# A change to a kernel

A Trainium2 kernel in raw Bass. Each change is traced through the code before it is run; then its result is given, and at the end why.

## The inputs

From the reference program:

~~~python
D_MODEL = 1024
BATCH = 1
SEQ = 512
DEPTH = 2
GROUP_WIDTH = 256
MIX_WIDTH = 4 * GROUP_WIDTH
Q_BLOCK = 128
EPS = 1e-6
D_FF = 2816
A_HEADS = 4
A_HEAD_DIM = 64
IDX_HEADS = 8
IDX_DIM = 32
TOPK_MAX = 256
REL_BUCKETS = 32
REL_MAX_DIST = 128
B_HEADS = 4
B_KEY_DIM = 32
B_VAL_DIM = 64
B_GATE_RANK = 16
B_GATE_TAU = 16.0
B_CHUNK = 64
C_CHANNELS = 256
C_KERNEL = 31
D_HEADS = 4
D_Q_RANK = 256
D_KV_RANK = 128
D_NOPE = 64
D_ROPE = 32
D_V = 64
D_QK = D_NOPE + D_ROPE
ROPE_THETA = 10000.0
IN_WIDTHS = (
    A_HEADS * A_HEAD_DIM, A_HEADS * A_HEAD_DIM, A_HEADS * A_HEAD_DIM,
    IDX_HEADS * IDX_DIM, IDX_DIM, IDX_HEADS,
    B_HEADS * B_KEY_DIM, B_HEADS * B_KEY_DIM, B_HEADS * B_VAL_DIM,
    B_GATE_RANK, B_HEADS * B_VAL_DIM,
    2 * C_CHANNELS,
    D_Q_RANK, D_KV_RANK, D_ROPE,
)
IN_WIDTH = sum(IN_WIDTHS)
N_EVEN = (DEPTH + 1) // 2
N_ODD = DEPTH // 2
HEAD_DIM = 64
ATT_HEADS = D_MODEL // (2 * HEAD_DIM)
ATT_WIDTH = ATT_HEADS * HEAD_DIM
ATT_BLOCK = 128
def setup_inputs(seed=0):
    out = dict(first_inputs(seed))
    for name, value in second_inputs(seed + 1).items():
        if name != "x":
            out[name + "_2"] = value
    return out
def setup_inputs(seed=0):
    import zlib
    import numpy as np
    out = dict(_drawn_inputs(seed))
    spreads = {}
    factors = {'a_q_norm': 6.361,
     'a_k_norm': 6.045,
     'd_qa_norm': 6.422,
     'd_kva_norm': 2.993,
     'd_q_norm': 6.984,
     'd_k_norm': 7.126,
     's5_a_re_2': 200.0,
     'rg_conv_b_2': 4.158,
     'rg_b_r_2': 64.0,
     'rg_b_i_2': 42.476,
     's5_a_im_2': 56.68,
     's5_log_dt_2': 60.368,
     's5_b_re_2': 64.0,
     's5_b_im_2': 64.0,
     's5_c_re_2': 64.0,
     's5_c_im_2': 64.0}
    for name, (base, spread) in spreads.items():
        noise = np.random.default_rng([zlib.crc32(name.encode()), seed]).standard_normal(out[name].shape)
        drawn = base * np.exp(spread * noise) if base else spread * noise
        out[name] = __import__('jax').numpy.asarray(drawn.astype(out[name].dtype))
    for name, factor in factors.items():
        out[name] = (out[name] * factor).astype(out[name].dtype)
    return out
~~~

## The kernel

This version passes the check below. Parts that the changes do not touch are left out, as marked.

~~~python
import math
from itertools import count
import numpy as np
import concourse.bass as bass
from concourse import mybir
from contextlib import ExitStack
F32 = mybir.dt.float32
F32R = mybir.dt.float32r
I32 = mybir.dt.int32
ALU = mybir.AluOpType
ACT = mybir.ActivationFunctionType
AX = mybir.AxisListType
P = 128
SEQ = 512
TB = SEQ // P
D = 1024
KD = D // P
# ... lines 18 to 29 left out
D_HEADS, D_NOPE, D_ROPE, D_V = 4, 64, 32, 64
# ... lines 31 to 38 left out
BIAS_N = 640
# ... lines 40 to 45 left out
def shape_constants():
# ... lines 47 to 57 left out
    half = D_ROPE // 2
    r96 = np.zeros((P, D_QK), f)
    for i in range(half):
        r96[D_NOPE + half + i, D_NOPE + i] = -1
        r96[D_NOPE + i, D_NOPE + half + i] = 1
# ... lines 63 to 77 left out
    fr = (f(10000.0) ** (-np.arange(half, dtype=f) / f(half))).astype(f)
# ... lines 79 to 81 left out
    for o in (D_NOPE, D_NOPE + half):
        c96[o:o + half], s96[o:o + half] = np.cos(ang), np.sin(ang)
# ... lines 84 to 159 left out
    if _label == "aq0":
        Z_SEQ.append(("iw",))
    for _ in range(Z_IDX[_u]):
        Z_SEQ.append(("idx",) + _left.pop(0))
Z_SEQ.append(("tok",))
assert not _left
Z_POS = {t[2]: n for n, t in enumerate(Z_SEQ) if t[0] == "z"}
NZ = len(Z_SEQ)
NIDX = len(IDX_UNITS)
E_BLOCKS = [("u", 1536), ("u", 1792), ("q", 0), ("q", 256), ("k", 512), ("k", 768), ("v", 1024), ("v", 1280)]
E_AFTER = {1: [("cd",)], 3: [("wv", 0), ("wv", 1)], 4: [("wv", 2), ("wv", 3), ("kt",)], 5: [("v", 0), ("ang",)],
           6: [("v", 1), ("sv", 0), ("tab",)], 7: [("v", 2), ("sv", 1)], 8: [("v", 3), ("sv", 2), ("sg", 0)],
           9: [("sv", 3), ("sg", 1)], 10: [("y", 0), ("sg", 2)], 11: [("y", 1), ("sg", 3)],
           12: [("y", 2), ("rot", 0), ("rot", 1)], 13: [("y", 3), ("rot", 2), ("rot", 3)],
           14: [("rot", 4), ("rot", 5)], 15: [("rot", 6), ("rot", 7)]}
E_SEQ = []
for _b, (_n, _c) in enumerate(E_BLOCKS):
    for _c in range(2):
        E_SEQ.append(("z", _b, _c, _n, 2 * (_b % 2) + _c))
        E_SEQ += E_AFTER.get(2 * _b + _c, [])
E_Z = [t for t in E_SEQ if t[0] == "z"]
# ... lines 181 to 188 stand in the diff
class Stage:
    def __init__(self, before, loads, result, ffn):
        self.loads, self.result, self.is_ffn = loads, result, ffn
        self.units, self.splits, self.results, self.ffns, self.slots = before
    def after(self):
        n = len(self.loads)
        return (self.units + n, self.splits + 1, self.results + self.result, self.ffns + self.is_ffn,
                [self.slots[q] + sum(l for m, l in enumerate(self.loads) if self.slot(m) == q) for q in range(SLOTS)])
    def slot(self, n):
        return (self.units + n) % SLOTS
    def loaded(self, n):
        q = self.slot(n)
        return 16 * (self.slots[q] + sum(l for m, l in enumerate(self.loads[:n + 1]) if self.slot(m) == q))
    def last_in(self, slots):
        return self.units + max(n for n in range(len(self.loads)) if self.slot(n) in slots) + 1
STAGES, _before = {}, (0, 0, 0, 0, [0] * SLOTS)
for _n in [(_k, _l) for _l in range(DEPTH) for _k in ("ffn1", "in", "out", "ffn2")] + [
        ("out", "even"), ("ffn", "even"), ("in", "odd"), ("out", "odd"), ("ffn", "odd")]:
    _ffn = _n[0].startswith("ffn")
    _loads = Z_LOADS if _n[0] == "in" and _n[1] != "odd" else [1] * (UNITS if _ffn else 2 * KD if _n[0] == "in" else KD)
    STAGES[_n] = Stage(_before, _loads, _n[0] != "in", _ffn)
# ... lines 210 to 222 left out
DOWN_BANKS = (0, 2, 4, 5, 6, 7, 1, 3)
MEAN_BANK = 4
MEAN_M = DOWN_BANKS.index(MEAN_BANK)
FIN_BANKS = (0, 2, 5, 4)
IN_BANKS = (0, 2, 1, 3)
Z_STAGES = [STAGES["in", _l] for _l in range(DEPTH)]
E_HALF = [(STAGES["out", "even"].slot(0) // 2 + _b) % 2 for _b in range(len(E_BLOCKS) + 2)]
Y_HYB, Y_EVEN, Y_ODD = [4, 5, 2, 3, 6, 7, 0, 1], [4, 5, 6, 7, 0, 1, 2, 3], list(range(KD))
# ... lines 231 to 241 left out
def program(nc, I, out):
    ctx = ExitStack()
    with ctx:
# ... lines 245 to 278 left out
        xn_lo = over("xn_lo", [P, KD, SEQ], "xn")
        xn_hi = over("xn_hi", [P, KD, SEQ], "hpad")
# ... lines 281 to 293 left out
        def T(n):
            return arena[:, n, :]
# ... lines 296 to 369 left out
        o_xc, o_r, o_i, o_gel = 9, 17, 25, 33
        o_fac = [C(n) for n in ("lnmult", "cos96", "sin96", "chunkmask")]
# ... lines 372 to 394 left out
        u_lo = sem("u_lo")
        unit_ps = sem("unit_ps")
        xn_hi_ready = sem("xn_hi_ready")
        xn_lo_ready = sem("xn_lo_ready")
# ... lines 399 to 509 left out
        oz_sb = sem("oz_sb")
        cv = sem("cv")
        og_ps = sem("og_ps")
        og_sb = sem("og_sb")
# ... lines 514 to 518 left out
        o_sqrt = sem("o_sqrt")
        o_gx = sem("o_gx")
        o_b = sem("o_b")
        o_h = sem("o_h")
        y_lru = sem("y_lru")
# ... lines 524 to 530 left out
        def sp_unit(sp, st, n, used=None):
# ... lines 532 to 581 left out
        def sp_out(sp, st, used, w, order):
            d = w.rearrange("(j p) n -> p j n", p=P)
            for n, k in enumerate(order):
# ... lines 585 to 663 left out
        def _(e):
# ... lines 665 to 695 left out
            st = STAGES["in", "odd"]
# ... lines 697 to 704 left out
            sp_out(sp, STAGES["out", "odd"], None, I["od_w_out_2"][0], Y_ODD)
            sp_ffn(sp, STAGES["ffn", "odd"], I["ffn_w_gate_2"][1], I["ffn_w_up_2"][1], I["ffn_w_down_2"][1])
# ... lines 707 to 727 left out
        def down_bank(m):
            return pb[DOWN_BANKS[m]][:, :]
# ... lines 730 to 735 left out
        def pe_ffn(pe, st, n, order=tuple(range(KD))):
            f, u0 = st.ffns, st.units
            def up_unit(bank, m):
                pe.e.wait_ge(u_lo.h, u0 + m + 1)
                for k in range(KD):
                    mm = split_product(pb[bank][:, :], st.slot(m), k, xn_hi[:, k, :], xn_lo[:, k, :], k == 0, k == KD - 1)
                mm.then_inc(unit_ps.h, 1)
            pe.e.wait_ge(u_lo.h, u0 + 2)
            if n < 3 * DEPTH:
                pe.e.wait_ge(x_ready.h, n * KD + (2 if n else KD))
            for j, k in enumerate(order):
                pe.e.wait_ge(xn_lo_ready.h, st.splits * KD + j + 1)
                for m in range(2):
                    mm = split_product(pb[2 * m][:, :], st.slot(m), k, xn_hi[:, k, :], xn_lo[:, k, :], j == 0, j == KD - 1)
# ... lines 750 to 756 left out
            with pe.e.Fori(0, NF // 2 - 1) as i:
                for c in range(2):
                    pair = f * NF + 2 * i + c
                    for g, (bank, taken, start) in enumerate(((c, g_scaled, 0), (2 + c, h_full, h_full.start))):
                        m = 4 + 2 * c + g
                        pe.e.wait_ge(u_lo.h, u0 + SLOTS * i + (m + 1))
                        pe.e.wait_ge(taken.h, pair + (start + 1))
                        for k in range(KD):
                            mm = split_product(pb[bank][:, :], st.slot(m), k, xn_hi[:, k, :], xn_lo[:, k, :], k == 0, k == KD - 1)
                        mm.then_inc(unit_ps.h, 1)
            u0 += 2 * NF
            pe.e.wait_ge(u_lo.h, u0 + 1)
            pe.e.wait_ge(h_lo_ready.h, f * NF + 1)
            for m in (2, 3, 4, 5, 0, 1, 6, 7):
                if m in (0, 6):
                    pe.e.wait_ge(g_scaled.h, (f + 1) * NF - (m == 0))
                if m in (1, 7):
                    pe.e.wait_ge(h_full.h, h_full.start + (f + 1) * NF - (m == 1))
                mm = split_product(down_bank(m), st.slot(2 * NF), m, h_hi[:, 0, :], h_lo[:, 0, :], True, False)
            mm.then_inc(unit_ps.h, 1)
            for k in range(1, SLOTS):
                pe.e.wait_ge(u_lo.h, u0 + k + 1)
                pe.e.wait_ge(h_lo_ready.h, f * NF + k + 1)
                down_unit(st.slot(2 * NF + k), h_hi[:, k, :], h_lo[:, k, :], False)
            with pe.e.Fori(0, NF // SLOTS - 1) as i:
                for q in range(SLOTS):
                    pe.e.wait_ge(u_lo.h, u0 + SLOTS * i + (SLOTS + q + 1))
                    pe.e.wait_ge(h_lo_ready.h, f * NF + SLOTS * i + (SLOTS + q + 1))
                    hi, lo = [t[:, bass.ds(SLOTS * i + (SLOTS + q), 1), :].rearrange("p a c -> p (a c)") for t in (h_hi, h_lo)]
                    down_unit(st.slot(2 * NF + q), hi, lo, False)
            for k in range(NF // SLOTS * SLOTS, NF):
                pe.e.wait_ge(u_lo.h, u0 + k + 1)
                pe.e.wait_ge(h_lo_ready.h, f * NF + k + 1)
                down_unit(st.slot(2 * NF + k), h_hi[:, k, :], h_lo[:, k, :], k == NF - 1)
        def pe_out(pe, st, order, free):
            for n, k in enumerate(order):
                pe.e.wait_ge(u_lo.h, st.units + n + 1)
                pe.e.wait_ge(xn_lo_ready.h, st.splits * KD + n + 1)
                if n:
                    down_unit(st.slot(n), xn_hi[:, k, :], xn_lo[:, k, :], n == KD - 1)
                else:
                    for m in (0, 1, 6, 7, 2, 4, 5, 3):
                        free(pe, m)
                        mm = split_product(down_bank(m), st.slot(0), m, xn_hi[:, k, :], xn_lo[:, k, :], True, False)
                    mm.then_inc(unit_ps.h, 1)
        def pe_z(pe, st):
            ni = 0
            for n, t in enumerate(Z_SEQ):
                bank = pb[n % 4]
                if n >= 4 and t[0] != "tok":
                    pe.e.wait_ge(z_sb.h, z_sb.by(pe.l, n - 3))
                if t[0] == "idx":
                    _, tb, h = t
                    if ni == 0:
                        pe.e.wait_ge(z_sb.h, z_sb.by(pe.l, Z_POS["ik"] + 1))
                    r = 32 * (h % 4)
                    N = (tb + 1) * P
                    nc.tensor.matmul(bank[:, 0:N], T(t_iq[h // 4])[r:r + 32, tb * P:(tb + 1) * P],
                                     T(t_ik)[r:r + 32, 0:N], start=True, stop=True).then_inc(idx_ps.h, 1)
                    ni += 1
                elif t[0] == "iw":
                    pe.e.wait_ge(z_sb.h, z_sb.by(pe.l, Z_POS["misc"] + 1))
                    r = slice(32, 32 + IDX_HEADS)
                    for tb in range(TB):
                        mm = nc.tensor.transpose(bank[:, 8 * tb:8 * tb + 8], T(t_iw)[r, tb * P:(tb + 1) * P], ident[r, r])
                    mm.then_inc(z_ps.h, 1)
                elif t[0] == "z":
                    _, u, label = t
                    M = MISC_W if label == "misc" else P
                    if u == 0:
                        pe.e.wait_ge(u_lo.h, st.units + 2)
                        for k in range(KD):
                            pe.e.wait_ge(xn_lo_ready.h, st.splits * KD + k + 1)
                            for m in range(2):
                                mm = split_product(pb[m][:, :], st.slot(m), k, z_hi[:, k, :], xn_lo[:, k, :], k == 0, k == KD - 1)
# ... lines 832 to 835 left out
                    pe.e.wait_ge(u_lo.h, st.units + u + 1)
                    for k in range(KD):
                        mm = split_product(bank[0:M, :], st.slot(u), k, z_hi[:, k, :], xn_lo[:, k, :], k == 0, k == KD - 1, M)
# ... lines 839 to 843 left out
                else:
                    pe.e.wait_ge(mn_ln.h, mn_ln.by(pe.l, 6))
                    for q in range(Z_TOK):
                        u = len(Z_LABELS) + q
                        pe.e.wait_ge(u_lo.h, st.units + u + 1)
                        wh, wl = [w[:, st.slot(u), :, :].rearrange("p k c -> p (k c)").rearrange("p (k c) -> p k c", k=2)
                                  for w in (w_hi, w_lo)]
                        for r in range(2):
                            k = 2 * q + r
                            for tb in range(TB):
# ... lines 854 to 857 left out
                                mm = nc.tensor.matmul(o, xn_lo[:, k, cols], wh[:, r, :], start=False, stop=(k == KD - 1))
# ... lines 859 to 1181 left out
        def pe_odd(pe):
            st = STAGES["in", "odd"]
            for n in range(2 * KD):
                if n == 0:
                    pe.e.wait_ge(u_lo.h, st.units + 2)
                    for k in range(KD):
                        pe.e.wait_ge(xn_lo_ready.h, st.splits * KD + k + 1)
                        for m in range(2):
                            mm = split_product(pb[2 * m][:, :], st.slot(m), k, xn_hi[:, k, :], xn_lo[:, k, :], k == 0, k == KD - 1)
# ... lines 1191 to 1196 left out
                pe.e.wait_ge(u_lo.h, st.units + n + 1)
                if n >= 4:
                    pe.e.wait_ge(oz_sb.h, n - 3)
                elif n == 2:
                    pe.e.wait_ge(x_ready.h, X1 + 2 * KD)
                for k in range(KD):
                    mm = split_product(pb[IN_BANKS[n % 4]][:, :], st.slot(n), k, xn_hi[:, k, :], xn_lo[:, k, :], k == 0, k == KD - 1)
                mm.then_inc(unit_ps.h, 1)
                if n in GATES_AT:
                    b = GATES_AT[n]
                    pe.e.wait_ge(cv.h, LRU_TAPS * (2 * b + 2))
                    if b:
                        pe.e.wait_ge(og_sb.h, 4 * b)
                    for g in range(2):
                        pe.e.wait_ge(w_in_sem[g].h, 16 * (DMA_ODD[g] + 1))
                        for m in (2 * b, 2 * b + 1):
                            for k in range(2):
                                mm = nc.tensor.matmul(pb[4 + 2 * g + m % 2][:, :], o_w[g][:, 2 * b + k, (m % 2) * P:(m % 2 + 1) * P],
                                                      T(o_xc + 2 * b + k), start=(k == 0), stop=(k == 1))
                            mm.then_inc(og_ps.h, 1)
            pe.e.wait_ge(og_sb.h, 2 * KD)
        @block.tensor
        def _(e):
# ... lines 1220 to 1223 left out
            half = BIAS_N // 2
            for q in range(2):
                nc.tensor.matmul(pb[6 + q][0:A_HEADS, 0:half], relb[0:33, :], C("onehot")[0:33, q * half:(q + 1) * half],
# ... lines 1227 to 1242 left out
            pe.e.wait_ge(pro_sb.h, 2 + 4)
            pe.e.wait_ge(bias_dma.h, 32)
            pe.e.wait_ge(norm_ln.h, turn(0) + 1)
            for h in range(A_HEADS):
                nc.tensor.matmul(pb[4 + h][:, :], C("flip"), arena[:, 8 + h, :], start=True, stop=True).then_inc(pro_ps.h, 1)
            for l in range(DEPTH):
                pe.l = l
                pe_ffn(pe, STAGES["ffn1", l], l * 3)
                pe_mean(pe, turn(l * 3 + 1))
                pe_z(pe, STAGES["in", l])
                pe_mixers(pe)
                pe_attention(pe, HYB_UNITS, HYB)
                pe_out(pe, STAGES["out", l], Y_HYB, att_free)
                pe_ffn(pe, STAGES["ffn2", l], l * 3 + 2, AFTER_OUT)
            pe.l = DEPTH
            n = 3 * DEPTH
            pe_mean(pe, turn(n))
            pe_even(pe, n)
            pe_attention(pe, E_UNITS, EVEN)
            pe_out(pe, STAGES["out", "even"], Y_EVEN, att_free)
            pe_mean(pe, post_turn(0), 0)
# ... lines 1264 to 1270 stand in the diff
            for n in range(2 * TB):
                q, tb = n // TB, n % TB
                pe.e.wait_ge(x_ready.h, X1 + 3 * KD + 4 * (q + 1))
                if n >= 4:
                    pe.e.wait_ge(fin_sb.h, n - 3)
                for k in range(4):
                    mm = nc.tensor.transpose(pb[FIN_BANKS[n % 4]][:, k * P:(k + 1) * P], x[:, 4 * q + k, tb * P:(tb + 1) * P], ident)
                mm.then_inc(fin_ps.h, 1)
        LN_EXP = "natural_log_exp_and_others"
        def act_squares(act, n):
            nc.scalar.preload_act_table_set(LN_EXP)
            for k in range(KD):
                act.e.wait_ge(x_ready.h, n * KD + (k + 1))
                nc.scalar.activation(T(SQ + k), x[:, k, :], ACT.Square).then_inc(sq_done.h, 1)
        def act_norm(act, n, st=None):
            act_squares(act, n)
            act.e.wait_ge(norm_ps.h, turn(n) + 1)
            nc.scalar.activation(T(RT), pb[MEAN_BANK][:, :], ACT.Ln, bias=C("eps")).then_inc(norm_ln.h, 1)
            act.e.wait_ge(norm_ln.h, turn(n) + 1)
            nc.scalar.activation(T(RT), T(RT), ACT.Exp, scale=-0.5).then_inc(norm_r.h, 1)
            if st:
                for k in range(KD):
# ... lines 1293 to 1295 left out
                    nc.scalar.activation(chunk_hi(st, k), xn[:, k, :], ACT.Copy).then_inc(xn_hi_ready.h, 1)
        def act_late_norm(act, n, st, g, order=tuple(range(KD))):
            if n == 0:
                act_units(act, st, 0, 2)
            else:
                for j, k in enumerate(order):
# ... lines 1302 to 1304 left out
                    nc.scalar.activation(xn_hi[:, k, :], x[:, k, :], ACT.Identity, scale=g(k)).then_inc(xn_hi_ready.h, 1)
                    nc.scalar.activation(T(SQ + j), x[:, k, :], ACT.Square).then_inc(sq_done.h, 1)
                act_units(act, st, 2, 4)
# ... lines 1308 to 1312 left out
            if n == 0:
                for k in range(KD):
                    nc.scalar.activation(xn_hi[:, k, :], x[:, k, :], ACT.Identity, scale=g(k)).then_inc(xn_hi_ready.h, 1)
# ... lines 1316 to 1318 left out
                act_units(act, st, 2, 4)
            nc.scalar.preload_act_table(ACT.Silu if st.is_ffn else ACT.Gelu_apprx_tanh)
        def chunk_hi(st, k):
            return (z_hi if st in Z_STAGES else xn_hi)[:, k, :]
        def split_unit(slot):
            nc.scalar.activation(w_hi[:, slot, :, :].rearrange("p k c -> p (k c)"), wunit[:, slot, :], ACT.Copy).then_inc(u_hi.h, 1)
        def act_ffn(act, st, then=None):
# ... lines 1326 to 1345 left out
            act_units(act, st, m + (NF - SLOTS) // SLOTS * SLOTS, UNITS)
            if then:
                act_units(act, then, 0, 2)
# ... lines 1349 to 1364 left out
        def act_z(act, st):
# ... lines 1366 to 1368 left out
            act_units(act, st, 2, 3)
            for n, t in enumerate(Z_SEQ):
# ... lines 1371 to 1383 left out
                elif t[0] == "z":
# ... lines 1385 to 1398 left out
                    act_units(act, st, u + 3, u + 4)
# ... lines 1400 to 1408 left out
                else:
                    act_units(act, st, NZU - 1, NZU)
# ... lines 1411 to 1476 left out
        def act_attention(act, units, ytile, st, order, mixed, then, first=None):
            U = len(units)
            for i in range(U + 6):
# ... lines 1480 to 1501 left out
                if u >= 0 and u % 8 == 7:
                    act.e.wait_ge(att_y.h, att_y.by(act.l, u // 8 + 1))
                    o = pb[5][:, :]
                    nc.scalar.activation(xn_hi[:, ytile(u // 8), :], o, ACT.Copy).then_inc(xn_hi_ready.h, 1)
                    nc.scalar.activation(y[:, ytile(u // 8), :], o, ACT.Copy).then_inc(y_att.h, 1)
                if 6 <= i < 10:
                    mixed(act, i - 6)
                    k = order[i - 6]
                    nc.scalar.activation(xn_hi[:, k, :], y[:, k, :], ACT.Copy).then_inc(xn_hi_ready.h, 1)
                if 12 <= i < 12 + SLOTS:
                    act_units(act, st, i - 12, i - 11)
            act_units(act, st, SLOTS, KD)
            if then:
                act_units(act, then, 0, 2)
        def act_units(act, st, a, b):
            for n in range(a, b):
                act.e.wait_ge(u_in[st.slot(n)].h, st.loaded(n))
                split_unit(st.slot(n))
# ... lines 1520 to 1527 left out
        def act_even(act):
# ... lines 1529 to 1546 left out
            for t in E_SEQ:
# ... lines 1548 to 1595 left out
                elif t[0] == "y":
# ... lines 1597 to 1600 left out
                    nc.scalar.activation(s5_yt[i % 2], pb[7][:, :], ACT.Gelu_apprx_tanh).then_inc(s5_gelu.h, 1)
# ... lines 1602 to 1608 left out
        def act_post(act, m, st):
            nc.scalar.preload_act_table_set(LN_EXP)
            for k in range(KD):
                if k < KD - 1:
                    act.e.wait_ge(down_ps.h, st.results * (KD - 1) + k + 1)
# ... lines 1614 to 1617 left out
            nc.scalar.activation(T(RT2), pb[MEAN_BANK][:, :], ACT.Ln, bias=C("eps")).then_inc(norm_ln.h, 1)
            act.e.wait_ge(norm_ln.h, post_turn(m) + 1)
            nc.scalar.activation(T(RT2), T(RT2), ACT.Exp, scale=-0.5).then_inc(norm_r.h, 1)
        def act_gates(act, b):
            for g in range(2):
                for m in (2 * b, 2 * b + 1):
                    act.e.wait_ge(og_ps.h, 4 * b + 2 * g + m % 2 + 1)
                    bcol = R2["rg_b_i_2" if g else "rg_b_r_2"] + m
                    nc.scalar.activation(T((o_i if g else o_r) + m), pb[4 + 2 * g + m % 2][:, :], ACT.Sigmoid,
                                         bias=col2[:, bcol:bcol + 1]).then_inc(og_sb.h, 1)
        def act_decay(act, half):
            act.e.wait_ge(og_sb.h, 2 * KD // 2 * (half + 1))
            act.e.wait_ge(sp_step.h, SP_STEPS)
            ks = range(LRU_HALF * half, LRU_HALF * (half + 1))
            for k in ks:
                if half:
                    act.e.wait_ge(o_b.h, k - LRU_HALF + 1)
                nc.scalar.activation(o_fac[k % LRU_HALF], T(o_r + k), ACT.Tanh, scale=spc[:, 7, k:k + 1]).then_inc(o_th.h, 1)
            for k in ks:
                act.e.wait_ge(o_th.h, k + 1)
                nc.scalar.activation(T(o_r + k), T(o_r + k), ACT.Exp, scale=spc[:, 7, k:k + 1]).then_inc(o_a.h, 1)
        def act_sqrt(act, half):
# ... lines 1640 to 1645 stand in the diff
            for n in range(2 * KD):
# ... lines 1647 to 1665 stand in the diff
        @block.scalar
        def _(e):
            act = Eng(e)
            e.sem_inc(sg_ready.h, sg_ready.start)
            act.e.wait_ge(rows_zero.h, 1)
            for i, n in enumerate(R1):
                e.dma_start(rows[R1[n]:R1[n] + 2 * KD, 0, :],
                            I[n].rearrange("l (k p) -> (l k) p", p=P)).then_inc(rows_in.h, 16)
            for l in range(DEPTH):
                for n, c in LAYER_ROWS:
                    r = l * NRL + RL[n]
                    w = I[n].shape[1]
                    if w == 64:
                        for q in range(2):
                            e.dma_start(rows[r:r + 1, 1, q * 64:(q + 1) * 64], I[n][l:l + 1, :]).then_inc(rows_in.h, 16)
                    elif w == D_QK:
                        e.dma_start(rows[r:r + 1, 1, 0:w], I[n][l:l + 1, :]).then_inc(rows_in.h, 16)
                    else:
                        e.dma_start(rows[r:r + c, 1, :], I[n][l].rearrange("(k p) -> k p", p=P)).then_inc(rows_in.h, 16)
                if l == 0:
                    half = BIAS_N // 2
                    bv4 = arena[0:A_HEADS, 20:22, 0:half]
                    for q in range(2):
                        act.e.wait_ge(pro_ps.h, q + 1)
                        nc.scalar.activation(bv4[:, q, :], pb[6 + q][0:A_HEADS, 0:half], ACT.Copy).then_inc(pro_sb.h, 1)
# ... lines 1691 to 1722 left out
            act_ffn(act, STAGES["ffn", "even"], STAGES["in", "odd"])
            act_post(act, 1, STAGES["ffn", "even"])
            act_late_norm(act, n + 2, STAGES["in", "odd"], lambda k: col1[:, R1["norm_mix_pre_2"] + KD + k:R1["norm_mix_pre_2"] + KD + k + 1])
            act_odd(act)
            act_post(act, 2, STAGES["out", "odd"])
            act_late_norm(act, n + 3, STAGES["ffn", "odd"], gain2(1))
            act_ffn(act, STAGES["ffn", "odd"])
            act_post(act, 3, STAGES["ffn", "odd"])
# ... lines 1731 to 1736 left out
        def dve_norm(dve, n, g, st=None):
# ... lines 1738 to 1746 left out
        def late_chunk(dve, st, g, j, k):
            dve.e.wait_ge(xn_hi_ready.h, st.splits * KD + j + 1)
            nc.vector.scalar_tensor_tensor(out=xn_lo[:, k, :], in0=x[:, k, :], scalar=g(k), in1=xn_hi[:, k, :].bitcast(F32),
                                           op0=ALU.mult, op1=ALU.subtract).then_inc(xn_lo_ready.h, 1)
        def split_chunk(dve, st, n, k):
            dve.e.wait_ge(xn_hi_ready.h, st.splits * KD + n + 1)
            nc.vector.tensor_tensor(xn_lo[:, k, :], xn[:, k, :], chunk_hi(st, k).bitcast(F32),
                                    ALU.subtract).then_inc(xn_lo_ready.h, 1)
        def split_rest(slot):
            nc.vector.tensor_tensor(w_lo[:, slot, :, :].rearrange("p k c -> p (k c)"), wunit[:, slot, :],
                                    w_hi[:, slot, :, :].rearrange("p k c -> p (k c)").bitcast(F32),
                                    ALU.subtract).then_inc(u_lo.h, 1)
        def dve_ffn(dve, st, n, then=None):
            f, u0 = st.ffns, st.units
            dve_units(dve, st, 2, 4)
            dve.e.wait_ge(norm_r.h, turn(n) + 1)
            with dve.e.Fori(0, NF // 2) as i:
                for c in range(2):
# ... lines 1765 to 1776 left out
                    nc.vector.tensor_tensor(lo, h, hi.bitcast(F32), ALU.subtract).then_inc(h_lo_ready.h, 1)
# ... lines 1778 to 1784 left out
            dve_units(dve, st, m + (NF - SLOTS) // SLOTS * SLOTS, UNITS)
            if then:
                dve_units(dve, then, 0, 2)
        def dve_results(dve, st, take, then, g, order=tuple(range(KD))):
            for m in range(KD + 2):
                if m < KD:
                    if m < KD - 1:
                        dve.e.wait_ge(down_ps.h, st.results * (KD - 1) + m + 1)
# ... lines 1793 to 1795 left out
                if m >= 2:
                    late_chunk(dve, then, g, m - 2, order[m - 2])
        def dve_take(dve, st, take):
            for m in range(KD):
                if m < KD - 1:
                    dve.e.wait_ge(down_ps.h, st.results * (KD - 1) + m + 1)
# ... lines 1802 to 1804 left out
        def dve_units(dve, st, a, b):
            for n in range(a, b):
                dve.e.wait_ge(u_hi.h, st.units + n + 1)
                split_rest(st.slot(n))
# ... lines 1809 to 1859 left out
        def dve_z_gate(dve):
# ... lines 1861 to 1864 left out
            nc.vector.tensor_tensor(b_la, b_mn, T(t_ab), ALU.subtract).then_inc(g_b.h, 1)
# ... lines 1866 to 1873 left out
            nc.vector.tensor_tensor(chunks(T(t_ab)), end, b, ALU.subtract).then_inc(g_b.h, 1)
            nc.vector.tensor_tensor(chunks(b_la), b, mid, ALU.subtract).then_inc(g_b.h, 1)
# ... lines 1876 to 1889 left out
        def dve_z(dve, st):
            ni = nc_ = nt = 0
            for n in range(2, NZU):
                dve_units(dve, st, n, n + 1)
# ... lines 1894 to 1988 left out
        def dve_attention(dve, units, st, order, then, first=None):
            U = len(units)
            for i in range(U + 2):
# ... lines 1992 to 2013 left out
                if 8 <= i < 12:
                    split_chunk(dve, st, i - 8, order[i - 8])
                if 15 <= i < 15 + SLOTS:
                    dve_units(dve, st, i - 15, i - 14)
                if i in (15, 23, 31):
                    n = 4 + (i - 15) // 8
                    y_copied(dve, n - 3)
                    split_chunk(dve, st, n, order[n])
            y_copied(dve, 4)
            split_chunk(dve, st, KD - 1, order[KD - 1])
            dve_units(dve, st, SLOTS, KD)
            dve_units(dve, then, 0, 2)
        def y_copied(dve, n):
            dve.e.wait_ge(y_att.h, y_att.by(dve.l, n))
        def dve_post(dve, m, st, gp, then=None, g=None):
# ... lines 2029 to 2032 left out
            for k in range(KD + 3):
# ... lines 2034 to 2044 left out
                if then and k >= 3:
                    late_chunk(dve, then, g, k - 3, k - 3)
# ... lines 2047 to 2049 left out
        def dve_even(dve):
            V = nc.vector
            ts, tt, stt = V.tensor_scalar, V.tensor_tensor, V.scalar_tensor_tensor
# ... lines 2053 to 2077 left out
            ts(c_n, c_n, MAGIC, None, ALU.subtract).then_inc(par.h, 1)
            done(6)
            tt(c_fr, c_t1, c_n, ALU.subtract).then_inc(par.h, 1)
# ... lines 2081 to 2083 left out
            stt(c_f2, c_fr, 0.25, c_t2, ALU.add, ALU.subtract).then_inc(par.h, 1)
# ... lines 2085 to 2088 left out
            ts(pow_c, pow_c, MAGIC, None, ALU.subtract).then_inc(par.h, 1)
            done(12)
            tt(pow_s, pow_a, pow_c, ALU.subtract).then_inc(par.h, 1)
# ... lines 2092 to 2094 left out
            stt(pow_c, pow_s, 0.25, pow_c, ALU.add, ALU.subtract).then_inc(par.h, 1)
# ... lines 2096 to 2098 left out
            ts(c_nre, c_nre, 1.0, None, ALU.subtract).then_inc(par.h, 1)
# ... lines 2100 to 2105 left out
            V.reciprocal(c_den, c_den).then_inc(par.h, 1)
# ... lines 2107 to 2115 left out
            tt(c_fim, c_t1, c_t2, ALU.subtract).then_inc(par.h, 1)
# ... lines 2117 to 2131 left out
            tt(b2, b2, t2, ALU.subtract).then_inc(par.h, 1)
# ... lines 2133 to 2151 left out
            ts(c_n, c_n, MAGIC, None, ALU.subtract).then_inc(par.h, 1)
            done(43)
            tt(c_fr8, c_t1, c_n, ALU.subtract).then_inc(par.h, 1)
# ... lines 2155 to 2162 left out
            ts(s5_cos, s5_cos, MAGIC, None, ALU.subtract).then_inc(par.h, 1)
            done(47)
            tt(s5_sin, s5_sin, s5_cos, ALU.subtract).then_inc(par.h, 1)
# ... lines 2166 to 2168 left out
            stt(s5_cos, s5_sin, 0.25, s5_cos, ALU.add, ALU.subtract).then_inc(par.h, 1)
# ... lines 2170 to 2177 left out
            for q in range(2):
                red = (T(45), W(10))[q]
                if q == 0:
                    V.tensor_copy(ang, T(e_pos).bitcast(I32)).then_inc(tab.h, 1)
# ... lines 2182 to 2191 left out
                ts(rnd, rnd, MAGIC, None, ALU.subtract).then_inc(tab.h, 1)
# ... lines 2193 to 2205 left out
            def state(i):
                dve.e.wait_ge(s5_g.h, i + 1)
                dve.e.wait_ge(sg_ps.h, i + 1)
                tt(s5_h[i], s5_h[i], pb[6][:, :], ALU.subtract).then_inc(s5_state.h, 1)
            def rotated(i):
# ... lines 2211 to 2227 left out
                for g in range(GQ):
                    cols = slice(g * S5_N, (g + 1) * S5_N)
                    r = c_r8[:, GQ * i + g:GQ * i + g + 1].to_broadcast([P, S5_N])
                    ins = V.tensor_tensor_scan(a1[:, cols], r, a0[:, cols], 0.0, ALU.mult, ALU.add)
# ... lines 2232 to 2242 left out
            V.reciprocal(S[3], S[3]).then_inc(sp_step.h, 1)
# ... lines 2244 to 2264 left out
                    dve.e.wait_ge(rot_ps.h, i + 1)
                    if i >= 2:
                        dve.e.wait_ge(rot_ready.h, i - 1)
                    tt(rope_t[i % 2], pb[2 + 2 * (i % 2)][:, :], T(e_sin), ALU.mult).then_inc(rot_s.h, 1)
                if i >= 1:
                    u = i - 1
                    t = T((e_q if u % 2 == 0 else e_k) + u // 2)
                    dve.e.wait_ge(rot_s.h, u + 1)
                    dve.e.wait_ge(rot_c.h, u + 1)
                    tt(t, t, rope_t[u % 2], ALU.add).then_inc(rot_ready.h, 1)
        def dve_odd(dve):
            V = nc.vector
            ts, tt, stt = V.tensor_scalar, V.tensor_tensor, V.scalar_tensor_tensor
            dve_units(dve, STAGES["in", "odd"], 2, 4)
            V.memset(xpad[:, :, 0:LRU_TAPS - 1], 0.0).then_inc(pad_zero.h, 1)
            def squares(half):
                for k in range(LRU_HALF * half, LRU_HALF * (half + 1)):
                    dve.e.wait_ge(o_a.h, k + 1)
                    dve.e.wait_ge(cv.h, LRU_TAPS * (k + 1))
                    tt(xpad[:, k, 0:SEQ], T(o_r + k), T(o_r + k), ALU.mult).then_inc(o_a2.h, 1)
                for k in range(LRU_HALF * half, LRU_HALF * (half + 1)):
# ... lines 2286 to 2312 stand in the diff
                for j in range(LRU_TAPS):
                    w = R2["rg_conv_w_2"] + j * KD + k
                    w = col2[:, w:w + 1]
                    src = xpad[:, k, j:j + SEQ]
                    if j == 0:
                        b = R2["rg_conv_b_2"] + k
                        ins = ts(T(o_xc + k), src, w, col2[:, b:b + 1], ALU.mult, ALU.add)
                    else:
# ... lines 2321 to 2337 stand in the diff
        def _(e):
            dve = Eng(e)
            e.sem_inc(h_full.h, h_full.start)
            nc.vector.memset(relb[32:64, :], NEG).then_inc(relb_neg.h, 1)
            for k in range(KD):
                dve.e.wait_ge(pro_ps.h, 2 + k + 1)
                nc.vector.tensor_copy(x[:, k, :], pb[k % 4][:, :]).then_inc(x_ready.h, 1)
            dve.e.wait_ge(rows_zero.h, 1)
            dve.e.wait_ge(ldt_in.h, 16)
            nc.vector.tensor_copy(rows[64:64 + SSM_G, 3, :], ldt[64:96, :].to_broadcast([SSM_G, P])).then_inc(ldt_row.h, 1)
            dve.e.wait_ge(consts_in.h, 16)
            dve.e.wait_ge(pro_sb.h, 2 + 4)
            for l in range(DEPTH):
                dve.l = l
                nc.vector.tensor_copy(cur[:, :], col2[:, bass.ds(l * NRL, NRL)]).then_inc(cur_ready.h, 1)
                nc.vector.tensor_copy(cur_dw[:, :], col3[:, bass.ds(l * TAPS * 2, TAPS * 2)]).then_inc(cur_ready.h, 1)
                dve.e.wait_ge(cur_ready.h, cur_ready.by(dve.l, 1))
                for n, s in (("a_q_norm", A_DIM ** -0.5), ("d_q_norm", D_QK ** -0.5)):
                    c = cur[:, RL[n]:RL[n] + 1]
                    nc.vector.tensor_scalar(c, c, float(s), None, ALU.mult).then_inc(cur_ready.h, 1)
                def gain(name):
                    return lambda k: col1[:, R1[name] + l * KD + k:R1[name] + l * KD + k + 1]
                ffn1, ffn2, z, o = [STAGES[n, l] for n in ("ffn1", "ffn2", "in", "out")]
                if l == 0:
                    dve_units(dve, ffn1, 0, 2)
# ... lines 2363 to 2386 left out
            dve_ffn(dve, STAGES["ffn", "even"], n + 1, STAGES["in", "odd"])
            dve_post(dve, 1, STAGES["ffn", "even"], gain2("norm_ffn_post_2", 0), STAGES["in", "odd"], gain2("norm_mix_pre_2", 1))
            dve_odd(dve)
            dve_post(dve, 2, STAGES["out", "odd"], gain2("norm_mix_post_2", 1), STAGES["ffn", "odd"], gain2("norm_ffn_pre_2", 1))
            dve_ffn(dve, STAGES["ffn", "odd"], n + 3)
            dve_post(dve, 3, STAGES["ffn", "odd"], gain2("norm_ffn_post_2", 1))
        def pool_pairs(pool, t, chunks=None):
            if chunks is not None:
                pool.e.wait_ge(xn_lo_ready.h, chunks)
# ... lines 2396 to 2398 left out
        def pool_ffn(pool, st, n):
            pool_pairs(pool, turn(n), (st.splits + 1) * KD if n else None)
# ... lines 2401 to 2405 left out
        def pool_units(pool, st, a, b):
            for n in range(a, b):
                q = st.slot(n)
                pool.e.wait_ge(u_hi.h, st.units + n + 1)
                nc.gpsimd.tensor_tensor(w_lo[:, q, :, :].rearrange("p k c -> p (k c)"), wunit[:, q, :],
                                        w_hi[:, q, :, :].rearrange("p k c -> p (k c)").bitcast(F32),
                                        ALU.subtract).then_inc(u_lo.h, 1)
# ... lines 2413 to 2447 left out
            pool.e.wait_ge(x_pow.h, 3 * S5_Q)
            pool.e.wait_ge(cd_sb.h, 2)
            for i in range(S5_Q):
                gs = slice(GQ * i, GQ * (i + 1))
                qm = s5_qm[:, gs, :].rearrange("p g (t c) -> p g t c", c=SSM_C)
                d1, d2 = [T(t).rearrange("p (g c) -> p g c", c=SSM_C)[:, gs, :].unsqueeze(2).to_broadcast([P, GQ, S5_L, SSM_C])
                          for t in (e_d1, e_d2)]
                tt(qm, power(e_ar, S5_L, i), d1, ALU.mult).then_inc(q_pow.h, 1)
                if i:
                    pool.e.wait_ge(q_pow.h, 3 * i)
                tt(s5_qt, power(e_ai, S5_L, i), d2, ALU.mult).then_inc(q_pow.h, 1)
                pool.e.wait_ge(q_pow.h, 3 * i + 2)
                tt(qm, qm, s5_qt, ALU.add).then_inc(q_pow.h, 1)
            for i in range(8):
                t = T((e_q if i % 2 == 0 else e_k) + i // 2)
                pool.e.wait_ge(rot_ps.h, i + 1)
                tt(t, t, T(e_cos), ALU.mult).then_inc(rot_c.h, 1)
            for c in range(4):
                pool.e.wait_ge(glu_sb.h, c + 1)
                tt(y[:, 4 + c, :].rearrange("p (n s) -> p s n", s=S5_L), T(e_u + c).rearrange("p (s n) -> p s n", s=S5_L),
                   T(e_glu + c).rearrange("p (s n) -> p s n", s=S5_L), ALU.mult).then_inc(y_ssm.h, 1)
# ... lines 2469 to 2475 stand in the diff
            nc.gpsimd.memset(rows[:, :, :], 0.0).then_inc(rows_zero.h, 1)
            pool.e.wait_ge(consts_in.h, 16)
            for l in range(DEPTH):
                pool.l = l
                pool_ffn(pool, STAGES["ffn1", l], 3 * l)
                pool.e.wait_ge(cur_ready.h, cur_ready.by(pool.l, 4))
                pool.e.wait_ge(unit_ps.h, STAGES["ffn1", l].units + 2 * NF)
                nc.gpsimd.memset(hpad[:, :, 0:TAPS - 1], 0.0)
                nc.gpsimd.memset(att_diag[:, :, :, :], 0.0)
                pool_pairs(pool, turn(3 * l + 1))
                pool_z(pool)
                pool_mixers(pool)
                pool_attention(pool)
                pool_ffn(pool, STAGES["ffn2", l], 3 * l + 2)
            pool.l = DEPTH
            n = 3 * DEPTH
            pool_pairs(pool, turn(n))
            pool_even(pool)
            pool_pairs(pool, post_turn(0))
            pool_ffn(pool, STAGES["ffn", "even"], n + 1)
            pool_pairs(pool, post_turn(1))
            pool_odd(pool)
            pool_pairs(pool, post_turn(2))
            pool_ffn(pool, STAGES["ffn", "odd"], n + 3)
# ... lines 2500 to 2507 left out
def kernel(**inputs):
# ... lines 2509 to 2514 left out
    I = {n[3:]: nc.dram_tensor(n, a.shape, mybir.dt.from_np(a.dtype), kind="ExternalInput").ap()
         for n, a in arrays.items()}
# ... lines 2517 to 2519 left out
    return r.results[0]["out_x"]
~~~

## The check

Each version is built for the chip and then run in the instruction-level simulator with its race detector on. The run must end, and the outputs must be finite and agree with the reference within bounds. A version can fail by a data race, a semaphore race, a deadlock, NaN or inf, wrong values, a read of memory that it has not written, or a refusal by the build. The simulator fills memory that was never written with NaN and refuses most reads of bytes that still belong to an earlier tile. The race detector takes semaphore waits and drains, with what follows from them, as order. Queue order serves between TensorE's matmuls and transposes, except in the row-tile case below; on another engine it does not order a compute instruction's write after an earlier compute instruction's read, whatever the distance. It also counts as data races, when nothing orders them, two engines on one PSUM bank and 32-partition quadrant, reads included; two matmuls from different row tiles of one tiling mode into one bank and quadrant; and two Pool instructions in which different Q7 cores both read or both write the same 16 partitions, the cores being counted from each operand's start partition. A wait on an engine's compute instruction covers its earlier compute instructions. Most reads of SBUF or PSUM bytes last written under another tensor's name are refused, padding included.

## Change 1, to the kernel above

~~~diff
--- before.py
+++ after.py
@@ -181,8 +181,9 @@
 MAGIC = float(1.5 * 2 ** 23)
 USE_ODD = len(E_BLOCKS) + 2
 DMA_ODD = [USE_ODD // 2] * 2
-GATES_AT = {5: 0, 7: 1, 9: 2, 11: 3}
+GATES_AT = {5: 0, 6: 1, 8: 2, 9: 3}
 LRU_HALF = 4
+GEL_LOOP = 6
 SLOTS = 4
 UNITS = 3 * NF
 assert NF % 2 == 0 and (2 * NF) % SLOTS == 0 and KD == 8
@@ -1264,7 +1265,7 @@
             pe_ffn(pe, STAGES["ffn", "even"], n + 1)
             pe_mean(pe, post_turn(1), 1)
             pe_odd(pe)
-            pe_out(pe, STAGES["out", "odd"], Y_ODD, lambda pe, m: None)
+            pe_out(pe, STAGES["out", "odd"], Y_ODD, lambda pe, m: pe.e.wait_ge(oz_sb.h, 2 * KD - (m != 3)))
             pe_mean(pe, post_turn(2), 2)
             pe_ffn(pe, STAGES["ffn", "odd"], n + 3)
             pe_mean(pe, post_turn(3), 3)
@@ -1640,6 +1641,9 @@
             for k in range(LRU_HALF * half, LRU_HALF * (half + 1)):
                 act.e.wait_ge(o_q.h, k + 1)
                 nc.scalar.activation(o_fac[k % LRU_HALF], o_fac[k % LRU_HALF], ACT.Sqrt, scale=-1.0).then_inc(o_sqrt.h, 1)
+        def act_gelu(act, k):
+            act.e.wait_ge(oz_sb.h, KD + k + 1)
+            nc.scalar.activation(T(o_gel + k), T(o_gel + k), ACT.Gelu_apprx_tanh).then_inc(og_sb.h, 1)
         def act_odd(act):
             act.e.wait_ge(pad_zero.h, 1)
             st, then = STAGES["in", "odd"], STAGES["out", "odd"]
@@ -1647,19 +1651,25 @@
                 act_units(act, st, n + 4, min(n + 5, 2 * KD))
                 if n in GATES_AT:
                     act_gates(act, GATES_AT[n])
-                if n in (7, 11):
-                    act_decay(act, (n - 7) // 4)
-                if n in (10, 14):
-                    act_sqrt(act, (n - 10) // 4)
-            act_units(act, then, 0, 2)
-            for k in range(KD):
-                act.e.wait_ge(oz_sb.h, KD + k + 1)
-                nc.scalar.activation(T(o_gel + k), T(o_gel + k), ACT.Gelu_apprx_tanh).then_inc(og_sb.h, 1)
+                if n in (6, 10):
+                    act_decay(act, (n - 6) // 4)
+                if n in (9, 12):
+                    act_sqrt(act, (n - 9) // 3)
+                if n == 12:
+                    act_units(act, then, 0, 1)
+                if n == 13:
+                    for k in range(GEL_LOOP - 1):
+                        act_gelu(act, k)
+                if n == 14:
+                    act_gelu(act, GEL_LOOP - 1)
+            act_units(act, then, 1, 2)
             for k in range(KD):
                 if k == 0:
                     act.e.wait_ge(unit_ps.h, st.units + 2 * KD)
                 act.e.wait_ge(y_lru.h, k + 1)
                 nc.scalar.activation(xn_hi[:, k, :], T(o_xc + k), ACT.Copy).then_inc(xn_hi_ready.h, 1)
+                if k < 2:
+                    act_gelu(act, GEL_LOOP + k)
                 act_units(act, then, k + 2, min(k + 3, SLOTS))
             act_units(act, then, SLOTS, KD)
             act_units(act, STAGES["ffn", "odd"], 0, 2)
@@ -2286,27 +2296,45 @@
                     dve.e.wait_ge(o_a2.h, k + 1)
                     fac = o_fac[k % LRU_HALF]
                     stt(fac, xpad[:, k, 0:SEQ], 1.0, fac, ALU.add, ALU.mult).then_inc(o_q.h, 1)
-            def scans(half):
-                for k in range(LRU_HALF * half, LRU_HALF * (half + 1)):
-                    dve.e.wait_ge(og_sb.h, 2 * KD // 2 * (half + 1))
+            def scans():
+                for k in range(LRU_HALF):
+                    dve.e.wait_ge(og_sb.h, 2 * KD // 2)
                     tt(T(o_i + k), T(o_i + k), T(o_xc + k), ALU.mult).then_inc(o_gx.h, 1)
-                for k in range(LRU_HALF * half, LRU_HALF * (half + 1)):
-                    dve.e.wait_ge(o_gx.h, k + 1)
-                    dve.e.wait_ge(o_sqrt.h, k + 1)
-                    tt(T(o_i + k), T(o_i + k), o_fac[k % LRU_HALF], ALU.mult).then_inc(o_b.h, 1)
-                    dve.e.wait_ge(o_b.h, k + 1)
-                    V.tensor_tensor_scan(T(o_xc + k), T(o_r + k), T(o_i + k), 0.0, ALU.mult, ALU.add).then_inc(o_h.h, 1)
-            st = STAGES["in", "odd"]
+                for k in range(LRU_HALF):
+                    scan(k)
+            def scan(k):
+                dve.e.wait_ge(o_gx.h, k + 1)
+                dve.e.wait_ge(o_sqrt.h, k + 1)
+                tt(T(o_i + k), T(o_i + k), o_fac[k % LRU_HALF], ALU.mult).then_inc(o_b.h, 1)
+                dve.e.wait_ge(o_b.h, k + 1)
+                V.tensor_tensor_scan(T(o_xc + k), T(o_r + k), T(o_i + k), 0.0, ALU.mult, ALU.add).then_inc(o_h.h, 1)
+            def rest(k):
+                dve.e.wait_ge(xn_hi_ready.h, then.splits * KD + k + 1)
+                dve.e.wait_ge(y_lru.h, k + 1)
+                tt(xn_lo[:, k, :], T(o_xc + k), xn_hi[:, k, :].bitcast(F32), ALU.subtract).then_inc(xn_lo_ready.h, 1)
+            def gated(k):
+                dve.e.wait_ge(o_h.h, k + 1)
+                dve.e.wait_ge(og_sb.h, 2 * KD + k + 1)
+                tt(T(o_xc + k), T(o_xc + k), T(o_gel + k), ALU.mult).then_inc(y_lru.h, 1)
+            st, then = STAGES["in", "odd"], STAGES["out", "odd"]
             dve.e.wait_ge(norm_r.h, turn(3 * DEPTH + 2) + 1)
             for n in range(2 * KD):
                 k = n
                 dve.e.wait_ge(unit_ps.h, st.units + n + 1)
                 dst = xpad[:, n, LRU_TAPS - 1:] if n < KD else T(o_gel + n - KD)
                 tt(dst, pb[IN_BANKS[n % 4]][:, :], gain_r, ALU.mult).then_inc(oz_sb.h, 1)
-                if n in (10, 14):
-                    squares((n - 10) // 4)
-                if n in (11, 15):
-                    scans((n - 11) // 4)
+                if n in (8, 12):
+                    squares((n - 8) // 4)
+                if n == 10:
+                    scans()
+                if n == 13:
+                    scan(4)
+                if n == 14:
+                    scan(5)
+                    gated(0)
+                    scan(6)
+                    rest(0)
+                    scan(7)
                 if n >= KD:
                     continue
                 dve.e.wait_ge(oz_sb.h, k + 1)
@@ -2321,17 +2349,13 @@
                         dve.e.wait_ge(cv.h, LRU_TAPS * k + j)
                         ins = stt(T(o_xc + k), src, w, T(o_xc + k), ALU.mult, ALU.add)
                     ins.then_inc(cv.h, 1)
-            then = STAGES["out", "odd"]
-            dve_units(dve, then, 0, 2)
-            for k in range(KD + 1):
-                if k < KD:
-                    dve.e.wait_ge(o_h.h, k + 1)
-                    dve.e.wait_ge(og_sb.h, 2 * KD + k + 1)
-                    tt(T(o_xc + k), T(o_xc + k), T(o_gel + k), ALU.mult).then_inc(y_lru.h, 1)
-                if k:
-                    dve.e.wait_ge(xn_hi_ready.h, then.splits * KD + k)
-                    tt(xn_lo[:, k - 1, :], T(o_xc + k - 1), xn_hi[:, k - 1, :].bitcast(F32), ALU.subtract).then_inc(xn_lo_ready.h, 1)
-                    dve_units(dve, then, k + 1, min(k + 2, SLOTS))
+            for k in range(1, KD):
+                gated(k)
+                if k == 2:
+                    dve.e.wait_ge(u_lo.h, then.units + 2)
+                if k in (2, 3):
+                    dve_units(dve, then, k, k + 1)
+                rest(k)
             dve_units(dve, then, SLOTS, KD)
             dve_units(dve, STAGES["ffn", "odd"], 0, 2)
         @block.vector
@@ -2469,7 +2493,13 @@
         def pool_odd(pool):
             st = STAGES["in", "odd"]
             pool_pairs(pool, turn(3 * DEPTH + 2), (st.splits + 1) * KD)
-            pool_units(pool, st, 4, 2 * KD)
+            pool_units(pool, st, 4, 2 * KD - 1)
+            pool.e.wait_ge(og_sb.h, 2 * KD)
+            pool.e.wait_ge(o_gx.h, LRU_HALF)
+            for k in range(LRU_HALF, KD):
+                nc.gpsimd.tensor_tensor(T(o_i + k), T(o_i + k), T(o_xc + k), ALU.mult).then_inc(o_gx.h, 1)
+            pool_units(pool, st, 2 * KD - 1, 2 * KD)
+            pool_units(pool, STAGES["out", "odd"], 0, 2)
         @block.gpsimd
         def _(e):
             pool = Eng(e)
~~~

### Trace

1. The diff, in order.
- Constants: `GATES_AT` becomes `{5: 0, 6: 1, 8: 2, 9: 3}`; `GEL_LOOP = 6` is new.
- `pe_out` for odd: `free` goes from nothing to a wait on `oz_sb` of `2 * KD - (m != 3)`; PSUM banks 0 to 7.
- `act_gelu`: one Gelu in place on `T(o_gel + k)`, waits `oz_sb`, increments `og_sb`.
- `act_odd`: decay at n = 6, 10; sqrt at 9, 12; `out` unit 0 split at 12; Gelu 0..4 at 13, 5 at 14, 6 and 7 between the `xn_hi` copies.
- `dve_odd`: squares at 8, 12; `scans()` at 10; `scan(4)` at 13; `scan(5)`, `gated(0)`, `scan(6)`, `rest(0)`, `scan(7)` at 14. The tail starts at k = 1.
- `pool_odd`: four `o_i * o_xc` products for k = 4..7, `in` unit 15 after them, then `out` units 0 and 1.

2. Gates on TensorE. Group b is issued after unit n and waits `cv` at `LRU_TAPS * (2 * b + 2)`. For b = 3 at n = 9 it needs taps of k = 7, which VectorE does at its n = 7, needing `unit_ps` of unit 7 only. Does b = 1 at n = 6 find banks 4..7 empty? It waits `og_sb >= 4`, and group 0 gives exactly four increments in `act_gates`. Group 3 waits 12, also met by gates alone: the first Gelu increment comes at ACT n = 13, after all 16 gate increments on the same engine. The counts hold.

3. ScalarE order. Decay 0 at n = 6 waits `og_sb >= 8`, after groups 0 and 1. Sqrt 0 at n = 9 waits `o_q` 1..4, made by `squares(0)` at VectorE n = 8, which waits `o_a` from decay 0. Decay 1 at n = 10 waits `og_sb >= 16` (group 3 at n = 9) and `o_b` 1..4, made by `scans()` at VectorE n = 10. That needs unit 10, whose split ACT did at n = 6. Sqrt 1 at n = 12 waits `o_q` 5..8 from `squares(1)` at VectorE n = 12. That needs unit 12, split at n = 8. No cycle here. The `o_fac` overwrite in decay 1 is held by the `o_b` wait, which follows the read of each `o_fac` tile.

4. Gelu waits. At ACT n = 13, k = 0..4 wait `oz_sb` up to 8 + 4 + 1 = 13, that is VectorE n = 12. At n = 14, k = 5 waits 14, VectorE n = 13. VectorE n = 13 then runs `scan(4)`, which needs `o_gx >= 5` and `o_sqrt >= 5`; the sqrt comes from ACT n = 12. The first of those is GpSimd's.

5. GpSimd. After units 4..14 it waits `og_sb >= 16` and `o_gx >= 4`. Can the two incrementers of `o_gx` mix? VectorE now does k = 0..3 only, and GpSimd starts at count 4, so a wait of 5 to 8 can be met only by its four. Its operands `o_i`, `o_xc` for k = 4..7 are SBUF. The gate matmuls that read `o_xc + 4..7` are done once ACT has evacuated them, which the `og_sb >= 16` covers. Then unit 15: its `u_hi` comes from ACT n = 11, before any dependence on unit 15. TensorE unit 15 waits for that `u_lo`. No cycle closes.

6. `u_lo` order at the tail. GpSimd makes `out` units 0 and 1, VectorE makes 2 and 3 after `dve.e.wait_ge(u_lo.h, then.units + 2)`. The two engines therefore do not mix their increments. The unit 0 split at ACT n = 12 waits on its `u_in` DMA; the guard on slot reuse in `sp_unit` is left out, so nothing is claimed from it.

7. VectorE n = 14. After `oz_sb` reaches 15 it runs `scan(5)`, then `gated(0)`, which needs `og_sb >= 17` from Gelu 0 at ACT n = 13. `rest(0)` needs `xn_hi_ready` for k = 0, which ACT gives after `unit_ps >= st.units + 16` and `y_lru >= 1`. TensorE unit 15 waits `oz_sb >= 12`, already met, and `u_lo` from step 5. So `rest(0)` is reached without a hang. Its write to `xn_lo[:, 0, :]` follows all 16 units, through ACT's `unit_ps` wait. Gelu 6 (`oz_sb >= 15`) comes after the k = 0 copy; Gelu 7 (16) after the k = 1 copy, which needs `gated(1)`, after VectorE n = 15. All met.

8. A consequence: `rest(0)` raises `xn_lo_ready` to `then.splits * KD + 1` while VectorE has not yet taken unit 15. Unit 15 sits in `IN_BANKS[15 % 4]` = `IN_BANKS[3]` = bank 3, and the read `tt(dst, pb[IN_BANKS[n % 4]][:, :], gain_r, ALU.mult)` for n = 15 follows `scan(6)`, `rest(0)` and `scan(7)`. Before the change the first such increment followed the whole n loop, so `pe_out` needed no `free`. Now `free` has to keep bank 3.

9. `pe_out` by hand, n = 0, k = 0. TensorE waits `u_lo >= st.units + 1` (GpSimd, independent of VectorE n = 15) and `xn_lo_ready >= st.splits * KD + 1` (`rest(0)`). Then m goes (0, 1, 6, 7, 2, 4, 5, 3), through `DOWN_BANKS = (0, 2, 4, 5, 6, 7, 1, 3)`:
- m = 0: bank 0, last read by VectorE n = 12, wait 15, safe.
- m = 1: bank 2, n = 13, wait 15, safe.
- m = 6: bank 1, n = 14, wait 15, exactly safe.
- m = 7: bank 3, n = 15, which is increment 16. `m != 3` is true, so the wait is 16 - 1 = 15.
- m = 3: wait 16, but this is `DOWN_BANKS[3]` = bank 5, a gate bank already emptied under `og_sb >= 16`.

The test compares the row index m with 3, whereas bank 3 is at m = 7.

10. Is m = 7 ordered after the n = 15 read by anything else? The waits TensorE passed before it are `oz_sb >= 15`, `xn_lo_ready` count 1, `u_lo` of `out` unit 0, and `og_sb >= 16`. All can be met by instructions before VectorE's n = 15 multiply: GpSimd's `out` unit 0 hangs on ACT n = 12, and `oz_sb` 15 is n = 14. The wait of 16 arrives only at m = 3, after the m = 7 write has been issued. So the matmul writing bank 3 and VectorE's read of it are unordered. The Trainium skill's PSUM page says two engines on one bank and quadrant must be guarded by a semaphore and that hardware does not arbitrate. TensorE has three small products to do before m = 7, while VectorE still has `scan(7)`. The write may even land first and spoil unit 15, but the missing order is there on every schedule.

11. Remaining places. `gated(k)` for 1..7 waits `o_h` and `og_sb` up to 24, all given. `rest(k)` waits `y_lru`, covering its read after write of `o_xc`. The gate banks 4..7 are free before `pe_out` by `pe.e.wait_ge(og_sb.h, 2 * KD)`. No other fault shows.

12. Weighing: waits and counters close with no cycle and no mixed increments. The one fault is the bank 3 overwrite at m = 7, guarded one increment short on every schedule. The forecast is a data race reported between TensorE's `pe_out` write and VectorE's read of unit 15; wrong values could follow from the same overlap, but the race comes first.

Verdict before the run: it fails with a data race (chance of passing: 4 in 100).

### Result

The version failed with a data race.

~~~text
PsumBankConflict: PSUM bank conflict (core 0): DVE READ(bank3) and the earlier PE WRITE(bank3) both use PSUM bank 3, partitions 0-31, and nothing orders them: the earlier instruction is PE instruction #11470 and engine DVE is only synchronized with PE instructions through #11458.
Prior Instruction I-8556 :  PE Matmult out=[dt.float32@bank3_set:[[512, 128], [1, 512]]] in=[dt.float32r@xn_lo_51_set:[[4096, 128], [1, 512]], dt.float32r@w_hi_50_set+896:[[4096, 128], [1, 128]]] start_tensor_calc=False stop_tensor_calc=False tile_size=(128, 128) tile_position=(0, 0) 
Current Instruction I-15613 : DVE TensorTensor wait:S[unit_ps]>=416 out=[dt.float32@arena_set+20480:[[23552, 128], [1, 512]]] in=[dt.float32@bank3_set:[[512, 128], [1, 512]], dt.float32@scratch_set+4096:[[5632, 128], [1, 512]]] op=AluOpType.mult  update:S[oz_sb]++1
~~~

## Trying a fix

Steps 9 and 10 found this fault. PE #11470 writes bank3 from `w_hi` offset 896, which is 7 * 128, hence m = 7, before DVE's unit 15 read raises `oz_sb` to 16. The full count must guard m = 7, since `DOWN_BANKS[7]` is 3.

~~~diff
--- before.py
+++ after.py
@@ -1266,5 +1266,5 @@
             pe_mean(pe, post_turn(1), 1)
             pe_odd(pe)
-            pe_out(pe, STAGES["out", "odd"], Y_ODD, lambda pe, m: pe.e.wait_ge(oz_sb.h, 2 * KD - (m != 3)))
+            pe_out(pe, STAGES["out", "odd"], Y_ODD, lambda pe, m: pe.e.wait_ge(oz_sb.h, 2 * KD - (m != 7)))
             pe_mean(pe, post_turn(2), 2)
             pe_ffn(pe, STAGES["ffn", "odd"], n + 3)
~~~

At m = 7 the wait becomes 16, so the bank 3 write follows VectorE's read of unit 15; rows 0, 1 and 6 need at most 15. The read needs only `unit_ps` of unit 15, already issued, so no cycle closes. Left-out slot guards and the later gated tail could still hide a second fault, but the counts traced there hold, so a pass is likely. Chance of passing: 93 in 100.

The patched version passed the check.

The run confirms that the full count at m = 7 orders the bank 3 write after the read; the patched version was not run on a chip. The patch cures the fault. In the TensorE queue m = 2, 4 and 5 now also come after the wait of 16, as m = 3 already did. "The read needs only `unit_ps` of unit 15" holds for its own wait alone: on VectorE it also comes after `scan(7)`, whose waits on `o_gx` and `o_sqrt` are met by GpSimd's products and by ScalarE's n = 12, neither of which needs `pe_out`, so still no cycle closes.

## Why change 1 failed

The deciding rule is the PSUM page of the Trainium skill: two engines on one bank and quadrant at once collide, without arbitration, so the fault is real on a chip too: through a collision, or through unit 15 being overwritten before it is read. In the kernel before the change the empty `free` sufficed: every `xn_lo` write of this stage followed the whole n loop, so the first `xn_lo_ready` wait covered the bank.

The trace in hindsight. Steps 8 to 10 decided it, with the right bank, row and counts, and the message and the patched version bear them out. Step 6 leaves slot reuse open, since the `sp_unit` lines are left out.

To carry over. When a change lets a consumer stage start before the last PSUM bank of the previous stage is read, map each guard's index through the bank table (`DOWN_BANKS[m]`) and check that the first write to each bank comes after a wait that covers the bank's last read; where the guard waits on the count that the reads themselves raise (here `oz_sb`), for the bank read last that is the full count, waited at that write or anywhere before it.
